# A change to a kernel

A Trainium2 kernel in raw Bass. Each change is traced through the code before it is run; then its result is given, and at the end why.

## The inputs

From the reference program:

~~~python
D_MODEL = 1024
BATCH = 1
SEQ = 1024
DEPTH = 1
SSD_HEADS = 8
SSD_HEAD_DIM = 64
SSD_INNER = SSD_HEADS * SSD_HEAD_DIM
SSD_GROUPS = 2
SSD_STATE = 128
SSD_CONV = 4
SSD_CHUNK = 128
SSD_XBC = SSD_INNER + 2 * SSD_GROUPS * SSD_STATE
DT_MIN = 0.001
DT_MAX = 0.1
MLA_HEADS = 8
MLA_NOPE = 64
MLA_ROPE = 32
MLA_QK = MLA_NOPE + MLA_ROPE
MLA_V = 64
MLA_Q_RANK = 256
MLA_KV_RANK = 128
MLA_INNER = MLA_HEADS * MLA_V
ROPE_THETA = 10000.0
ATTN_BLOCK = 128
MAX_POS_OFFSET = 4096
D_MIX = SSD_INNER + MLA_INNER
IN_SPLITS = (SSD_INNER, SSD_XBC, SSD_HEADS, MLA_Q_RANK, MLA_KV_RANK, MLA_ROPE)
D_IN_PROJ = sum(IN_SPLITS)
MOE_GROUPS = 4
MOE_EXPERTS_PER_GROUP = 8
MOE_EXPERTS = MOE_GROUPS * MOE_EXPERTS_PER_GROUP
MOE_TOP_K = 2
MOE_FF = 256
N_MOD = 6
EPS = 1e-6
kernel_name = "hymba_ssd_mla_hmoe_block"
~~~

The reference program's inputs, by name, type and shape:

~~~text
x: float32 [1, 1024, 1024]
c: float32 [1, 1024]
positions: int32 [1, 1024]
ada_w: float32 [1, 1024, 6144]
ada_b: float32 [1, 6144]
pre_norm_mix: float32 [1, 1024]
post_norm_mix: float32 [1, 1024]
pre_norm_ffn: float32 [1, 1024]
post_norm_ffn: float32 [1, 1024]
w_in: float32 [1, 1024, 1960]
conv_w: float32 [1, 4, 1024]
conv_b: float32 [1, 1024]
dt_bias: float32 [1, 8]
a_log: float32 [1, 8]
d_skip: float32 [1, 8]
ssd_norm: float32 [1, 512]
q_norm: float32 [1, 256]
w_uq: float32 [1, 256, 8, 96]
kv_norm: float32 [1, 128]
w_ukv: float32 [1, 128, 8, 128]
mla_out_norm: float32 [1, 512]
w_out: float32 [1, 1024, 1024]
w_group_router: float32 [1, 1024, 4]
b_group_router: float32 [1, 4]
w_expert_router: float32 [1, 1024, 32]
b_expert_router: float32 [1, 4, 8]
w_gate: float32 [1, 32, 1024, 256]
w_up: float32 [1, 32, 1024, 256]
w_down: float32 [1, 32, 256, 1024]
~~~

## The kernel

This version passes the check below. Parts that the changes do not touch are left out, as marked.

~~~python
import math
from contextlib import ExitStack
import numpy as np
import concourse.bass as bass
from concourse import mybir
F32 = mybir.dt.float32
BF16 = mybir.dt.bfloat16
I32 = mybir.dt.int32
ALU = mybir.AluOpType
ACT = mybir.ActivationFunctionType
AX_X = mybir.AxisListType.X
P = 128
# ... lines 13 to 18 left out
def hybrid_block(nc, x, c, positions, ada_w, ada_b, pre_norm_mix, post_norm_mix, pre_norm_ffn,
# ... lines 20 to 23 left out
    NT = T // P
    KC = D // P
# ... lines 26 to 41 left out
    NG, EPG = b_expert_router.shape[1:]
    E = NG * EPG
# ... lines 44 to 50 left out
    with ctx:
        def sem(name):
            return ctx.enter_context(nc.semaphore(name))
        at = [(nc.sbuf_base + 31) // 32 * 32]
# ... lines 55 to 59 left out
        ident = keep("ident", [P, P])
# ... lines 61 to 97 left out
        rstd = keep("rstd", [P, 8, NT])
# ... lines 99 to 101 left out
        rb_row = keep("rb_row", [P, NG + E])
# ... lines 103 to 105 left out
        HT = P // 2
        RING = 6
        NTILE = (E + 2 * T // HT) // 2
# ... lines 109 to 113 left out
        free_i = keep("free_i", [P, E], I32)
# ... lines 115 to 117 left out
        def place(name, off, shape, dt=F32):
            return nc.alloc_sbuf_tensor_at(name, shape, dt, offset=REGION + off)
        W_IN_B = KC * w_in.shape[2] * 4
        R_A = 0
# ... lines 122 to 124 left out
        R_U = R_Z + NT * IN_SSD * 4
# ... lines 126 to 178 left out
        SLIM = R_U + 8192
        slim = [place(f"slim{i}", SLIM + 256 * i, [P, NT, H]) for i in range(14)]
        dt_x, dt_abs, dt_e, dt_s, dt_z, dt_r, dt_m, dt_all, adt, acs, tot, dec_in, dec_out, dec_all = slim
        big = lambda name, off: place(name, off, [P, D])
        h2_T = place("h2_T", R_A + 81920, [P, KC, P])
        cat = big("cat", R_A + 86016)
        cat_T = [place(f"cat_T{i}", o, [P, KC, P]) for i, o in enumerate((R_A + 90112, R_S))]
        h2 = [big(f"h2_{i}", R_U + 4096 * i) for i in range(2)]
        x2 = [big(f"x2_{i}", R_S + 4096 * (i + 1)) for i in range(2)]
        y_sc = big("y_sc", R_S + 12288)
        h2_rows = nc.dram_tensor("h2_rows", [T, D], F32).ap()
        y_rows = nc.dram_tensor("y_rows", [2 * T, D], F32).ap()
        x2_rows = nc.dram_tensor("x2_rows", [T, D], F32).ap()
        mod_out = nc.dram_tensor("mod_out", [ada_w.shape[2] // (2 * D) - 1, 2 * D], F32).ap()
# ... lines 193 to 198 stand in the diff
        LANE = HT
        front = lambda name, off, shape: nc.alloc_sbuf_tensor_at(name, shape, F32, offset=FRONT + off)
        logits = front("logits", 0, [P, NT, NG + E])
        both = front("both", 1152, [P, NT, E])
        before = front("before", 2176, [P, NT, E])
        lm, cand = (front(f"lm{i}", 3200 + 128 * i, [P, E]) for i in range(2))
        g_max = front("top0", 3584, [P, NT])
        code = front("code", 3680, [P, 1])
        g_code, g_mask = (front(f"g_code{i}", 3712 + 32 * i, [P, NG]) for i in range(2))
        rev = front("rev", 3776, [P, E])
        rank, high, lane = (front(f"rank{i}", 3904 + 64 * i, [P, 2, NT]) for i in range(3))
        g_ex = front("g_ex", 4096, [P, NT, NG])
# ... lines 211 to 219 left out
        picked = place("picked", R_S + 20480, [P, 2, NT, E])
        prod = place("prod", R_S + 22528, [P, 2, NT, E])
        half_oh = place("half_oh", R_S + 12288, [P, 2, NT, 2 * NTILE])
        late = lambda name, i, shape: place(name, R_S + 4096 + 128 * i, shape)
        n_half, base_t, near32, incl, upto, off_row, off_hit = (late(f"late{i}", i, [P, E])[:, :] for i in range(7))
# ... lines 225 to 233 left out
        assert len(W_OFF) == RING and all(o % 32 == 0 for o in W_OFF) and E * 4 == 128
# ... lines 235 to 255 left out
        PS = ctx.enter_context(nc.psum_tensor("PS", [P, 8, HALF], F32))
        BANK = [PS[:, i, :] for i in range(8)]
# ... lines 258 to 262 left out
        NAMES = """c_loaded small_loaded masks_made x_loaded0 x_loaded1 x_loaded2 x_loaded3 x_loaded4 x_loaded5 x_loaded6 x_loaded7
            win_x_loaded0 win_x_loaded1 win_x_loaded2 win_x_loaded3 win_rest_loaded ada_loaded0 ada_loaded1 hs_dve win_hi_loaded
            first_loaded0 first_loaded1 first_loaded2 first_loaded3 first_loaded4 first_loaded5 first_loaded6 first_loaded7
            first_copied first_turned first_small ada_row_loaded rows_loaded c_ready ada_step acc_ready mod1_ready mod_rows_ready
            mod_summed sq_done rstd_done xn_done xT_done hT_act hT_dve unit_done unit_act unit_dve z_done z_read
            rest_done rest_read conv_done conv_silu consts_T consts_read angle_done trig_done c_sq_done
            w_up_loaded kpe_step kpe_spread cn_done cT_done cT_read rope_step kn_done kn_act kn_dve qn_done qn_act qn_dve
            kpeT_done kpe_act kpe_dve kpe_copied pad_zeroed qpe_done qpeT_done qpe_act qpe_dve v_done v_read
            qk_done max_done exp_done pT_done pT_dve pT_act pv_done inv_done o_copied oT_done o_read dt_pos dt_exp a_exp adt_done cums_done cums_read cums_exp ssd_xT ssd_cb ssd_rows
            ssd_diag ssd_off ssd_state ssd_cbm ssd_arg ssd_xd ssd_xsk ssd_m ssd_y1 ssd_prev ssd_b ssd_exp
            ssd_xds ssd_prevd ssd_y ssd_offr fold_pool fold_pe fold_dve w_out_loaded ssd_ysum y_sq_done cat_done catT_done catT_act catT_dve yo_done
            yo_sq y_out x_res_loaded0 x_res_loaded1 x2_done x2_sq h2_half h2_done h2_stored0 h2_stored1 h2T_done
            h2T_act h2T_dve lg_done lg_read w_r_loaded rt_both w_loaded0 w_loaded1 w_loaded2 w_loaded3 w_loaded4 w_loaded5 pool_step dve_step""".split()
        S = {n: sem(n) for n in NAMES}
        LATE = """tx_done tx_act tx_dve gu_done silu_done hid_done th_done th_read dn_done ye_act ye_dve ye_stored0
# ... lines 278 to 291 stand in the diff
        block_in = nc.Block()
        block = block_in.__enter__()
        ROW0 = 2 * D
        PARTS = ada_w.shape[2] // ROW0
        ada_v = ada_w[0].rearrange("(p k) n -> p k n", k=KC)
        first_v = ada_w[0][:, 0:ROW0].rearrange("(p k) (s q f) -> p k s q f", k=KC, s=2, q=NQ)
        win_v = w_in[0].rearrange("(k p) n -> p k n", p=P)
        XC0, XC1 = IN_SSD, IN_SSD + CH
        col = lambda v: v[0].rearrange("(p k) -> p k", k=v.shape[1] // P)
        rows = lambda v, n=P: v.partition_broadcast(n)
        def ada_place(n):
            return ada_later[n % 2], n % 2, (n - KC) // 2 + 1
# ... lines 304 to 315 left out
        def pe_rows(h):
            return slice(NOPE, QK) if h % 2 == 0 else slice(ROPE, NOPE)
        def nope_rows(h):
            return slice(h % 2 * NOPE, (h % 2 + 1) * NOPE)
# ... lines 320 to 324 left out
        def _(sp):
            def load_ada(n):
                part, k = n // KC, n % KC
# ... lines 328 to 330 left out
                sp.dma_start(buf[:, :], ada_v[:, k, part * ROW0:(part + 1) * ROW0]).then_inc(S[f"ada_loaded{i}"], 16)
            def load_x(t):
                sp.dma_start(x_in[t][:, :], x[0, t * P:(t + 1) * P, :]).then_inc(S[f"x_loaded{t}"], 16)
            def load_first(q, i):
                n, ks = 2 * q + i, slice(i * KC // 2, (i + 1) * KC // 2)
                for s_ in range(2):
                    sp.dma_start(ada_first[n][:, :, s_, :], first_v[:, ks, s_, q, :]).then_inc(S[f"first_loaded{n}"], 16)
            def load_win_x(q):
                ks = slice(q * KQ, (q + 1) * KQ)
# ... lines 340 to 349 left out
            for c0 in range(HALF, CH, CH // 4):
                c1 = c0 + CH // 4
                sp.dma_start(w_x[:, :, c0:c1], win_v[:, :, XC0 + c0:XC0 + c1]).then_inc(S["win_hi_loaded"], 16)
# ... lines 353 to 371 left out
            for part in range(PARTS - 1):
                sp.dma_start(mod_out[part].rearrange("(q n) -> q n", n=HALF), mod4[part][0:P:32, :]).then_inc(S["ada_row_loaded"], 16)
# ... lines 374 to 378 left out
            sp.dma_start(w_r[:, :, 0:NG], w_group_router[0].rearrange("(p k) n -> p k n", k=KC)).then_inc(S["w_r_loaded"], 16)
            sp.dma_start(w_r[:, :, NG:], w_expert_router[0].rearrange("(p k) n -> p k n", k=KC)).then_inc(S["w_r_loaded"], 16)
        pool_steps = [0]
        def inverse_root(pool, q, t, ready, value, n=1, done="rstd_done"):
            pool.wait_ge(ready, value)
            pool_steps[0] += 1
            pool.tensor_scalar(rstd[:, q:q + n, t], stat[:, q:q + n, t], EPS, None, ALU.add).then_inc(S["pool_step"], 1)
            pool.wait_ge(S["pool_step"], pool_steps[0])
            pool.tensor_tensor(rstd[:, q:q + n, t], rstd[:, q:q + n, t], minus_half[:, 0:n], ALU.pow)\
                .then_inc(S[done], 1)
        @block.gpsimd
        def _(pool):
# ... lines 391 to 403 left out
            pool.affine_select(out=ident[:, :], in_=ones[:, :], pattern=[[-1, P]], compare_op=ALU.is_equal,
# ... lines 405 to 417 left out
            for i, (part, v_) in enumerate(((0, post_norm_mix), (1, pre_norm_ffn), (1, post_norm_ffn))):
                for r in range(2):
                    c0 = (i == 2) * 2 + r
                    pool.dma_start(norm4[part][32 * c0:32 * (c0 + 1), :], rows(v_[0, r * HALF:(r + 1) * HALF], 32))\
# ... lines 422 to 455 left out
            pool.wait_ge(S["a_exp"], 1)
            link(pool.tensor_tensor(f(adt), f(dt_all), a_row[:, :].unsqueeze(1).to_broadcast([P, NT, H]), ALU.mult))
            pool.tensor_scalar(f(adt), f(adt), -1.0, None, ALU.mult).then_inc(S["adt_done"], 1)
            pool.wait_ge(S["w_r_loaded"], 32)
            pool.wait_ge(S["ada_row_loaded"], 16 * 4 * (PARTS - 1))
            for i, v in enumerate((B2, A2)):
                link(pool.tensor_tensor(fold[:, :, :], v[:, :].rearrange("p (j k) -> p k j", k=KC), ident[:, :].unsqueeze(1).to_broadcast([P, KC, P]), ALU.mult))
# ... lines 463 to 467 left out
            by_channel = lambda c0: modc[:, c0:c0 + KC].unsqueeze(2).to_broadcast([P, KC, NG + E])
            link(pool.tensor_tensor(fold_r[:, :, :], w_r[:, :, :], by_channel(0), ALU.mult))
# ... lines 470 to 473 left out
            pool.tensor_tensor(w_r[:, :, :], w_r[:, :, :], by_channel(KC), ALU.mult).then_inc(S["fold_pool"], 1)
        @block.scalar
        def _(act):
# ... lines 477 to 486 left out
            def raw_half(t):
                act.wait_ge(S["xT_done"], t + 1)
                act.activation(hT[:, 0:KC // 2, t * P:(t + 1) * P], BANK[t % 2 * 2].rearrange("p (k n) -> p k n", n=P), ACT.Copy)\
# ... lines 490 to 496 left out
            def unit_of(n):
                hh, ct = n // NCT, n % NCT
                act.wait_ge(S["unit_done"], n + 1)
                act.activation(xbc[:, ct, PAD + hh * HALF:PAD + (hh + 1) * HALF], BANK[4 + n % 4][:, :],
                               ACT.Copy).then_inc(S["unit_act"], 1)
# ... lines 502 to 517 left out
            act.dma_start(rb_row[:, 0:NG], rows(b_group_router[0])).then_inc(S["small_loaded"], 16)
            act.dma_start(rb_row[:, NG:], rows(b_expert_router[0].rearrange("g e -> (g e)"))).then_inc(S["small_loaded"], 16)
# ... lines 520 to 532 left out
            def latent_T(t):
                act.wait_ge(S["cT_done"], t + 1)
                cols, b = slice(t * P, (t + 1) * P), latent_bank(t)
                for k in range(QC):
                    act.activation(cT[:, k, cols], BANK[b][:, k * P:(k + 1) * P], ACT.Copy, scale=qn_col[:, k:k + 1])
                act.activation(cT[:, QC, cols], BANK[b][:, QC * P:RKC * P], ACT.Copy,
# ... lines 539 to 555 left out
            for hh in range(NH2):
                half = slice(hh * HALF, (hh + 1) * HALF)
                for p in range(PAIRS):
                    act.wait_ge(S["kn_done"], hh * PAIRS + p + 1)
                    act.activation(kT[2 * p][nope_rows(0), half], BANK[2 + p][nope_rows(0), :], ACT.Copy)\
# ... lines 561 to 563 left out
                for p in range(PAIRS):
# ... lines 565 to 567 left out
                    act.activation(qT[2 * p][nope_rows(0), half], BANK[2 + p][nope_rows(0), :], ACT.Copy, scale=SCALE)\
                        .then_inc(S["qn_act"], 1)
                if hh == 0:
                    for n in range(NH2):
                        act.wait_ge(S["kpeT_done"], n + 1)
                        act.activation(kT[0][pe_rows(0), n * HALF:(n + 1) * HALF], BANK[n][pe_rows(0), :], ACT.Copy)\
                            .then_inc(S["kpe_act"], 1)
                for t in range(hh * NT // 2, (hh + 1) * NT // 2):
                    act.wait_ge(S["v_done"], t + 1)
                    act.activation(v_sb[t][:, :, :], BANK[4 + t % 2].rearrange("p (h d) -> p h d", d=V), ACT.Copy)\
                        .then_inc(S["v_read"], 1)
                act.wait_ge(S["qpeT_done"], hh * NT // 2 + NT // 2)
                for j in (0, 2):
                    for g in range(2):
                        act.activation(qT[4 * g + j][pe_rows(j), half], BANK[6 + g][j * ROPE:(j + 1) * ROPE, :],
                                       ACT.Copy, scale=SCALE).then_inc(S["qpe_act"], 1)
            act.activation(a_row[:, :], a_row[:, :], ACT.Exp).then_inc(S["a_exp"], 1)
            for st in range(UNITS + 1):
# ... lines 586 to 588 left out
                if st < UNITS:
                    p, i, u = unit(st)
                    n, q, b = (i + 1) * P, st // (2 * QUAD), st % 2
                    act.wait_ge(S["max_done"], st + 1)
# ... lines 593 to 596 left out
                    act.activation(probs[b][:, 0:n], PS[:, 2 * b:2 * b + 2, :].rearrange("p a n -> p (a n)")[:, 0:n],
                                   ACT.Exp, bias=row_max[:, b:b + 1],
                                   accum_out=row_sum[:, q % 2, i % QUAD, u:u + 1]).then_inc(S["exp_done"], 1)
                if st >= 1 and unit(st - 1)[1] >= QUAD:
# ... lines 601 to 604 left out
                    act.activation(probsT[g % 4][:, HALF:n], BANK[5][:, 0:n - HALF], ACT.Copy).then_inc(S["pT_act"], 1)
        step_dve = [0]
        @block.vector
        def _(dve):
# ... lines 609 to 615 left out
            def normed(t):
                dve.wait_ge(S["rstd_done"], t + 1)
                dve.tensor_scalar(x_in[t][:, :], x_in[t][:, :], rstd[:, 0, t:t + 1], None, ALU.mult)\
# ... lines 619 to 623 left out
            def ada_chunk(n):
                part, k = n // KC, n % KC
                buf, i, loads = ada_place(n)
                dve.wait_ge(S[f"ada_loaded{i}"], 16 * loads)
                if k == 0:
                    if part > 1:
                        dve.wait_ge(S["mod_summed"], part - 1)
# ... lines 631 to 650 left out
            def first_scaled(q):
# ... lines 652 to 654 left out
                ks = slice(q * KQ, (q + 1) * KQ)
# ... lines 656 to 689 left out
            for o, quarter in ((sin_t, 0.0), (cos_t, 0.25)):
# ... lines 691 to 694 left out
                for part in (turn2, turn3):
                    link(dve.scalar_tensor_tensor(o[:, :, :], turn[:, :, :], -part, o[:, :, :], ALU.mult, ALU.add))
                link(dve.tensor_scalar(o[:, :, :], o[:, :, :], quarter * 2 * math.pi, 3.1415925, ALU.add, ALU.min))
                dve.tensor_scalar(o[:, :, :], o[:, :, :], -3.1415925, None, ALU.max).then_inc(S["angle_done"], 1)
            def add_bias_row(part):
                dve.wait_ge(S["ada_step"], (part + 1) * KC)
                dve.wait_ge(S["ada_row_loaded"], 16 * part)
                dve.tensor_tensor(acc[0:1, :], acc[0:1, :], ada_row[0:1, :], ALU.add).then_inc(S["acc_ready"], 1)
            def mod_rows(part):
                dve.wait_ge(S["rows_loaded"], 16 * 6)
                dve.wait_ge(S["mod_summed"], part)
                lo, hi = slice(0, P // 2), slice(P // 2, P)
                b, o, w = BANK[2], mod4[part - 1], norm4[part - 1]
                if part == 1:
# ... lines 709 to 746 left out
            def latent(t):
                dve.wait_ge(S["rstd_done"], NT + t + 1)
                cols = slice(t * P, (t + 1) * P)
                dve.tensor_scalar(c_n[:, 0:QC, cols], u2[:, t, 0:RQ].rearrange("p (n k) -> p k n", k=QC), rstd[:, 1, t:t + 1], None, ALU.mult)
                dve.tensor_scalar(c_n[:, QC, cols], u2[:, t, RQ:RQ + RKV], rstd[:, 2, t:t + 1], None, ALU.mult)\
# ... lines 752 to 788 left out
            for hh in range(NH2):
                half = slice(hh * HALF, (hh + 1) * HALF)
# ... lines 791 to 812 left out
            for st in range(UNITS + 5):
                if st < UNITS:
                    n, b = (unit(st)[1] + 1) * P, st % 2
                    dve.wait_ge(S["qk_done"], st + 1)
                    dve.tensor_reduce(row_max[:, b:b + 1], PS[:, 2 * b:2 * b + 2, :].rearrange("p a n -> p (a n)")[:, 0:n],
                                      AX_X, ALU.max, negate=True).then_inc(S["max_done"], 1)
# ... lines 819 to 823 left out
                    dve.tensor_copy(probsT[g % 4][:, 0:n], BANK[4][:, 0:n]).then_inc(S["pT_dve"], 1)
# ... lines 825 to 840 left out
        def _(pe):
            pe.wait_ge(S["masks_made"], 1)
            def x_T(t):
# ... lines 844 to 847 left out
                for k in range(KC):
                    last = pe.transpose(BANK[t % 2 * 2 + k // 4][:, k % 4 * P:(k % 4 + 1) * P], x_in[t][:, k * P:(k + 1) * P], ident[:, :])
# ... lines 850 to 861 left out
            def first_turn(q):
                pe.wait_ge(S["first_copied"], q + 1)
                pe.transpose(BANK[1 if q else 5][:, 0:P], mod_rows4[q][:, :], ident[:, :]).then_inc(S["first_turned"], 1)
            def warm(n):
                for _ in range(n):
                    pe.matmul(BANK[6][:, 0:P], ident[:, :], ones[:, :], start=True, stop=True)
# ... lines 868 to 874 left out
            pe.transpose(BANK[7][:, 0:3 * KC], first_rows[:, :], ident[0:3 * KC, 0:3 * KC]).then_inc(S["first_turned"], 1)
# ... lines 876 to 879 left out
            def mod_sum(part):
                pe.wait_ge(S["acc_ready"], part)
                if part == 1:
                    pe.wait_ge(S["hT_act"], NT)
                    pe.wait_ge(S["hT_dve"], NT)
                else:
                    pe.wait_ge(S["mod_rows_ready"], part - 1)
# ... lines 887 to 914 left out
            for n in range(4, NH2 * NCT):
                if n == 4:
# ... lines 917 to 920 left out
                    pe.transpose(BANK[0][:, 0:m], conv_rows[:, :], ident[0:m, 0:m])
                    pe.transpose(BANK[0][:, P:P + NT], pos_f[:, :], ident[0:NT, 0:NT]).then_inc(S["consts_T"], 1)
# ... lines 923 to 929 left out
            def latent_T(t):
# ... lines 931 to 935 left out
                for k in range(RKC):
                    last = pe.transpose(BANK[latent_bank(t)][:, k * P:(k + 1) * P], c_n[:, k, t * P:(t + 1) * P], ident[:, :])
# ... lines 938 to 976 left out
            def turned_query_pe(t):
# ... lines 978 to 981 left out
                for g in range(2):
                    last = pe.transpose(BANK[6 + g][:, t % 4 * P:(t % 4 + 1) * P], q_pe[t % 2][:, g * P:(g + 1) * P], ident[:, :])
                last.then_inc(S["qpeT_done"], 1)
            for hh in range(NH2):
# ... lines 986 to 993 left out
                if hh == 0:
                    pe.wait_ge(S["kpe_spread"], 1)
                    pe.wait_ge(S["cT_read"], NT)
                    for n in range(NH2):
                        for j in range(4):
                            last = pe.transpose(BANK[n][:, j * P:(j + 1) * P],
                                                k_rep[:, n * 4 + j, :, :].rearrange("p a d -> p (a d)"), ident[:, :])
# ... lines 1001 to 1028 left out
            for st in range(UNITS + 5):
                if st < UNITS:
# ... lines 1031 to 1036 left out
                    if st >= 2:
                        pe.wait_ge(S["exp_done"], st - 1)
                    for c0 in range(0, (i + 1) * P, HALF):
                        c1 = min(c0 + HALF, (i + 1) * P)
                        pe.matmul(BANK[2 * b + c0 // HALF][:, 0:c1 - c0], qT[h][0:depth(h), i * P:(i + 1) * P],
                                  kT[h][0:depth(h), c0:c1], start=True, stop=c1 < (i + 1) * P)
                    pe.matmul(BANK[2 * b + i // 4][:, i % 4 * P:(i % 4 + 1) * P], ident_b[:, :], causal_b[:, :],
                              start=False, stop=True).then_inc(S["qk_done"], 1)
# ... lines 1045 to 1059 left out
                if 1 <= st <= UNITS:
                    g, i = st - 1, unit(st - 1)[1]
                    pe.wait_ge(S["exp_done"], g + 1)
# ... lines 1063 to 1066 left out
                    for j in range(i + 1):
                        last = pe.transpose(BANK[4 + j // 4][:, j % 4 * P:(j % 4 + 1) * P],
                                            probs[g % 2][:, j * P:(j + 1) * P], ident[:, :])
                    last.then_inc(S["pT_done"], 1)
                for q in range(GROUPS):
                    if st == last_unit(q) + 4:
                        pe.wait_ge(S["o_copied"], q + 1)
                        for c in range(QUAD):
                            last = pe.transpose(BANK[6 + q % 2][:, c * P:(c + 1) * P], o_sb[q % 2][:, c * P:(c + 1) * P], ident[:, :])
# ... lines 1076 to 1096 left out
        EB = NG
# ... lines 1098 to 1104 left out
        def steps(eng, run):
            eng.wait_ge(S["pairs_made"], 1)
            n_steps = eng.snap(eng.value_load(free_i[0:1, E - 1:E], min_val=1, max_val=NTILE))
# ... lines 1108 to 1117 left out
        with nc.Block() as block:
            @block.sync
            def _(sp):
# ... lines 1121 to 1134 left out
                sp.dma_start(acs_rows.rearrange("c (h l) -> (c h) l", l=P), acs_T[:, :]).then_inc(S["acs_out"], 16)
                sp.wait_ge(S["acs_out"], 16)
# ... lines 1137 to 1168 left out
                sp.wait_ge(S["lg_done"], NT)
                load_down(sp, 5, 5)
                def landed(e):
                    for part in "wud":
                        sp.wait_ge(S[f"{part}_loaded{e % RING}"], 16 * (e // RING + 1))
                        sp.sem_inc(S[f"{part}_ready"], 1)
# ... lines 1175 to 1183 left out
                for e in range(RING, E):
# ... lines 1185 to 1195 left out
                landed(E - 2)
                landed(E - 1)
                used = last_step(E - RING + 2)
# ... lines 1199 to 1204 left out
                more = sp.snap(last_step(E - 1))
# ... lines 1206 to 1214 left out
                for h in range(D // HALF):
                    sp.wait_ge(S["o_done"], NT + h)
                    cols = slice(h * HALF, (h + 1) * HALF)
# ... lines 1218 to 1220 left out
            def _(pool):
# ... lines 1222 to 1257 left out
                pool.wait_ge(S["idx_read"], 1)
                gather(pool, 0)
                gather(pool, 1)
                def scatter(n):
                    b = n % 2
                    if n == 0:
                        pool.wait_ge(S["dst_read"], 1)
# ... lines 1265 to 1284 left out
            def _(pe):
# ... lines 1286 to 1291 left out
                pe.matmul(BANK[5][:, 0:NG + E], ones[:, :], fold_r[:, 0, :], start=True, stop=True).then_inc(S["fold_pe"], 1)
                def busy(bank, n):
                    for _ in range(n):
                        pe.matmul(BANK[bank][:, 0:P], ident[:, :], ones[:, :], start=True, stop=True)
# ... lines 1296 to 1307 left out
                def turned(ch):
                    if ch:
                        pe.wait_ge(S["ssd_prev"], ch)
                    for j in range(NX):
                        last = pe.transpose(BANK[0][:, j * P:(j + 1) * P], chan(j, ch), ident[:, :])
# ... lines 1313 to 1316 left out
                    for g in range(G):
                        pe.transpose(BANK[1][:, g * P:(g + 1) * P], chan(NX + g, ch), ident[:, :])
# ... lines 1319 to 1349 left out
                def cat_T_of(t):
# ... lines 1351 to 1359 left out
                    for k in range(KC):
                        last = pe.transpose(BANK[4 + k // 4][:, k % 4 * P:(k % 4 + 1) * P], cat[:, k::KC], ident[:, :])
# ... lines 1362 to 1376 left out
                        last = pe.matmul(BANK[out_bank(t) + j], cat_T[t % 2][:, k, :],
                                         w_out_sb[:, k, j * HALF:(j + 1) * HALF], start=(k == 0), stop=(k == KC - 1))
                        if m == 2 * KC - 1:
                            last.then_inc(S["yo_done"], 1)
                def h2_T_of(t):
                    pe.wait_ge(S["x2_done"], t + 1)
                    pe.wait_ge(S["catT_act"], min(t + 3, NT))
                    pe.wait_ge(S["catT_dve"], min(t + 3, NT))
                    if t:
                        pe.wait_ge(S["lg_read"], t)
                    for k in range(KC):
                        last = pe.transpose(BANK[4 + k // 4][:, k % 4 * P:(k % 4 + 1) * P], x2[t % 2][:, k::KC], ident[:, :])
# ... lines 1389 to 1394 stand in the diff
                        if k == KC // 2:
                            pe.wait_ge(S["h2T_act"], t + 1)
                        last = pe.matmul(BANK[4][:, 0:NG + E], h2_T[:, k, :], w_r[:, k, :], start=(k == 0), stop=(k == KC - 1))
                    last.then_inc(S["lg_done"], 1)
                for t in range(-3, NT):
                    if t == -2 or t == -1:
                        busy(7, 6)
                    if tile(t + 2):
                        diagonal(t + 2)
                    if t == -1:
                        busy(7, 4)
                    if tile(t + 3):
                        turned(t + 3)
                        decay_rows(t + 3, 0)
                    if t == -2:
                        busy(7, 7)
                    if t == -1:
                        cat_T_of(0)
# ... lines 1413 to 1421 stand in the diff
                        pe.wait_ge(S["cums_read"], 2)
                        busy(7, 5)
                    if tile(t + 3):
                        decay_rows(t + 3, 1)
                    if tile(t + 1):
                        project(t + 1, 4, 8)
# ... lines 1428 to 1436 stand in the diff
                        project(t + 1, 12, 14)
                    if 0 <= t < NT - 2:
                        h2_T_of(t)
                    if tile(t + 1):
                        project(t + 1, 14, 16)
                pe.wait_ge(S["rt_both"], NT - 1)
                pe.matmul(BANK[2][:, 0:(NT - 1) * E], tri_lt[:, :], both[:, 0:NT - 1, :].rearrange("p t e -> p (t e)"), start=True, stop=False)
                pe.matmul(BANK[2][:, 0:(NT - 1) * E], ones[:, :], before[:, 0:NT - 1, :].rearrange("p t e -> p (t e)"), start=False, stop=True)\
                    .then_inc(S["rank_early"], 1)
                pe.wait_ge(S["y_out"], NT - 1)
                for j in range(D // HALF):
                    pe.matmul(BANK[6 + j], ident[:, :], B2[:, j * HALF:(j + 1) * HALF], start=True, stop=False)
                busy(3, 10)
                h2_T_of(NT - 1)
                route(NT - 1)
                pe.wait_ge(S["h2_scaled"], 1)
                for j in range(D // HALF):
                    last = pe.matmul(BANK[6 + j], h2_diag[:, :], y_sc[:, j * HALF:(j + 1) * HALF], start=False, stop=True)
                last.then_inc(S["h2_sum"], 1)
                busy(5, 2)
                for b in (2, 3):
                    pe.matmul(BANK[b][:, 0:E], ones[:, :], before[:, NT - 1, :], start=True, stop=False)
                pe.wait_ge(S["rt_both"], NT)
                pe.matmul(BANK[2][:, 0:E], ones[:, :], both[:, NT - 1, :], start=False, stop=True).then_inc(S["counts_done"], 1)
                pe.matmul(BANK[3][:, 0:E], tri_lt[:, :], both[:, NT - 1, :], start=False, stop=True).then_inc(S["ranks_done"], 1)
                busy(5, 14)
                pe.wait_ge(S["h2_done"], NT)
                for i, (j, t0, t1) in enumerate(SLOT_PARTS):
                    pe.wait_ge(S["slots_done"], i + 1)
                    pe.wait_ge(S["lanes_scaled"], j + 1)
# ... lines 1467 to 1469 left out
                last.then_inc(S["idx_done"], 1)
                busy(5, 24)
                def tokens_T(n, lower):
                    if lower:
                        pe.wait_ge(S[f"xg_loaded{n % 2}"], 16 * (n // 2 + 1))
                    for k in range(KC // 2) if lower else range(KC // 2, KC):
                        last = pe.transpose(BANK[k // 4][:, k % 4 * P:(k % 4 + 1) * P], x_g[n % 2][:, k::KC], ident[:, :])
# ... lines 1477 to 1479 left out
                def gate_up(n, w):
# ... lines 1481 to 1487 left out
                    for s_ in range(2):
# ... lines 1489 to 1492 left out
                        for k in range(KC):
# ... lines 1494 to 1496 left out
                            for u in range(2):
                                rows_ = slice(u * HT, (u + 1) * HT)
# ... lines 1499 to 1501 left out
                def hidden_T(n):
                    if n:
                        pe.wait_ge(S["th_read"], FC * n)
                    for k in range(FC):
                        pe.wait_ge(S["hid_done"], FC * n + k + 1)
                        pe.transpose(BANK[HID_BANK[k]][:, 0:P], hid[n % 2][:, k, :], ident[:, :]).then_inc(S["th_done"], 1)
                def down(n, w):
# ... lines 1509 to 1516 left out
                    for j in range(D // HALF):
                        for k in range(FC):
                            if j == 0 and k:
                                pe.wait_ge(S["th_read"], FC * n + k + 1)
                            for u in range(2):
                                rows_ = slice(u * HT, (u + 1) * HT)
# ... lines 1523 to 1554 left out
            def _(act):
# ... lines 1556 to 1559 left out
                def b_of(ch):
# ... lines 1561 to 1563 left out
                    act.activation(b_tok[ch % 2][:, :], BANK[1][:, 0:G * P], ACT.Copy).then_inc(S["ssd_b"], 1)
# ... lines 1565 to 1579 left out
                def cat_half(t):
# ... lines 1581 to 1583 left out
                    for k in range(KC // 2):
                        last = act.activation(cat_T[t % 2][:, k, :], BANK[4][:, k * P:(k + 1) * P], ACT.Copy, scale=cat_gain[:, k:k + 1])
                    last.then_inc(S["catT_act"], 1)
                def out_square(t):
                    act.wait_ge(S["yo_done"], t + 1)
                    act.wait_ge(S["y_sq_done"], min(2 * (t + 2), 2 * NT))
                    if t:
                        act.wait_ge(S["x2_sq"], t)
                    act.activation(junk[:, :], PS[:, out_bank(t):out_bank(t) + 2, :].rearrange("p a n -> p (a n)"),
                                   ACT.Square, scale=D ** -0.5, accum_out=stat[:, 5, t:t + 1]).then_inc(S["yo_sq"], 1)
                def x2_square(t):
                    act.wait_ge(S["x2_done"], t + 1)
                    act.wait_ge(S["yo_sq"], t + 1)
                    act.wait_ge(S["y_sq_done"], min(2 * (t + 3), 2 * NT))
                    act.activation(junk[:, :], x2[t % 2][:, :], ACT.Square, scale=D ** -0.5,
                                   accum_out=stat[:, 6, t:t + 1]).then_inc(S["x2_sq"], 1)
# ... lines 1600 to 1613 stand in the diff
                        y_squares(t + 2)
                    if tile(t):
                        x2_square(t)
                    if tile(t + 3):
                        exp_of(t + 3, 0)
                        exp_of(t + 3, 1)
                    if t == -2:
                        y_squares(0)
                    if tile(t + 2) and t >= -1:
# ... lines 1623 to 1628 stand in the diff
                        last = act.activation(lane_v[:, j, t, :], lane_oh[:, j, t, :], ACT.Copy, scale=v_tab[:, j, t:t + 1])
                    last.then_inc(S["lanes_scaled"], 1)
                    if j == 0:
                        act.wait_ge(S["h2_sum"], 1)
                        act.wait_ge(S["h2_stored1"], 16 * (NT // 2 - 1))
                        act.activation(h2[1][:, :], PS[:, 6:8, :].rearrange("p a n -> p (a n)"), ACT.Copy).then_inc(S["h2_done"], 1)
                act.wait_ge(S["route_act"], 1)
                act.activation(g_ex[:, :, :], g_ex[:, :, :], ACT.Exp).then_inc(S["router_exp"], 1)
                act.wait_ge(S["route_act"], 2)
                act.activation(e2[:, :], e2[:, :], ACT.Exp).then_inc(S["router_exp"], 1)
                def tx(n):
                    b = n % 2
# ... lines 1641 to 1643 left out
                    act.activation(xg_T[b][:, 0:KC // 2, :], BANK[0].rearrange("p (k n) -> p k n", n=P), ACT.Copy)\
# ... lines 1645 to 1651 left out
                def y_of(n):
# ... lines 1653 to 1656 left out
                    act.activation(y_e[b][:, 0:HALF], BANK[5], ACT.Copy).then_inc(S["ye_act"], 1)
                def source(n):
                    w = slot_of(act, 2 * n + 1)
                    return w, act.value_load(pair_i[2 * n + 1:2 * n + 2, 1:2], min_val=1, max_val=E)
                def nearer(n, w, need):
# ... lines 1662 to 1665 left out
                    act.activation(near_gu[:, 0, 0:half], w[:, 0:half], ACT.Copy).then_inc(S["near_half"], 1)
                    act.activation(near_gu[:, 0, half:], w[:, half:2 * half], ACT.Copy).then_inc(S["near_gu_act"], 1)
                    act.wait_ge(S["u_ready"], need)
                    act.sem_inc(S["u_here"], 1)
                def nearer_down(n, w, need):
                    act.wait_ge(S["d_ready"], need)
                    act.sem_inc(S["d_here"], 1)
                    if n:
                        act.wait_ge(S["dn_done"], n)
                    act.activation(near_dn[0][:, :], w[:, 2 * KC * FF + 0 * D:2 * KC * FF + 1 * D], ACT.Copy).then_inc(S["near_dn_act"], 1)
# ... lines 1676 to 1693 left out
                def scaled(t):
                    act.wait_ge(S[f"yg_loaded{t}"], 16)
                    act.activation(y_sum[t][:, :], y_g[t][:, 0, :], ACT.Copy, scale=wts[:, 0, t:t + 1])\
# ... lines 1697 to 1710 left out
            def _(dve):
# ... lines 1712 to 1725 left out
                dve.tensor_tensor(rb_row[:, :], BANK[5][:, 0:NG + E], rb_row[:, :], ALU.add).then_inc(S["fold_dve"], 1)
# ... lines 1727 to 1785 left out
                def joined(t):
# ... lines 1787 to 1789 left out
                    dve.tensor_scalar(cat[:, 0:IN_SSD], zs[:, t, :], rstd[:, 3, t:t + 1], None, ALU.mult)
                    dve.tensor_scalar(cat[:, IN_SSD:], y_mla[:, t, :], rstd[:, 4, t:t + 1], None, ALU.mult)\
# ... lines 1792 to 1799 left out
                def scaled_out(t):
                    dve.wait_ge(S["rstd_yo"], t + 1)
                    yb = PS[:, out_bank(t):out_bank(t) + 2, :].rearrange("p a n -> p (a n)")
                    dve.scalar_tensor_tensor(y_sc[:, :], yb, rstd[:, 5, t:t + 1], G1[:, :], ALU.mult, ALU.mult)\
                        .then_inc(S["y_out"], 1)
                def x2_of(t):
                    dve.wait_ge(S["y_out"], t + 1)
                    dve.wait_ge(S[f"x_res_loaded{t % 2}"], 16 * (t // 2 + 1))
                    dve.tensor_tensor(x2[t % 2][:, :], y_sc[:, :], x2[t % 2][:, :], ALU.add).then_inc(S["x2_done"], 1)
                def h2_of(t):
                    dve.wait_ge(S["rstd_x2"], t + 1)
                    if t >= 2:
                        dve.wait_ge(S[f"h2_stored{t % 2}"], 16 * (t // 2))
                    dve.scalar_tensor_tensor(h2[t % 2][:, :], x2[t % 2][:, :], rstd[:, 6, t:t + 1], A2[:, :], ALU.mult, ALU.mult)\
                        .then_inc(S["h2_half"], 1)
                def shifted(t):
                    dve.wait_ge(S["h2_half"], t + 1)
                    dve.tensor_tensor(h2[t % 2][:, :], h2[t % 2][:, :], B2[:, :], ALU.add).then_inc(S["h2_done"], 1)
# ... lines 1818 to 1830 stand in the diff
                    lg = logits[:, t, 0:NG]
                    link(dve.tensor_reduce(g_max[:, t:t + 1], lg, AX_X, ALU.max))
                    link(dve.scalar_tensor_tensor(g_code[:, :], lg, g_max[:, t:t + 1], rev[:, 0:NG], ALU.is_equal, ALU.mult))
                    link(dve.tensor_reduce(code[:, :], g_code[:, :], AX_X, ALU.max))
                    link(dve.tensor_scalar(g_mask[:, :], g_code[:, :], code[:, :], NEG, ALU.is_lt, ALU.mult))
                    link(dve.tensor_tensor(lm[:, :].rearrange("p (g e) -> p g e", e=EPG), logits[:, t, EB:].rearrange("p (g e) -> p g e", e=EPG),
                                           g_mask[:, :].unsqueeze(2).to_broadcast([P, NG, EPG]), ALU.add))
                    link(dve.max(top8[:, t, :], lm[:, :]))
                    link(dve.max_index(at8[:, :], top8[:, t, :], lm[:, :]))
                    link(dve.tensor_copy(cand[:, 0:2], at8[:, 0:2]))
                    for j in range(2):
                        ins = dve.tensor_scalar(picked[:, j, t, :], iota_row[:, 0:E], cand[:, j:j + 1], None, ALU.is_equal)
# ... lines 1843 to 1848 left out
                def own_rank(t0, t1, b):
                    n = t1 - t0
                    rk = BANK[b][:, 0:n * E].rearrange("p (t e) -> p t e", e=E)
# ... lines 1852 to 1855 left out
                def own_lane(t0, t1):
                    r, hi, lo = (v[:, :, t0:t1] for v in (rank, high, lane))
                    link(dve.tensor_scalar(hi, r, HT / 2 - 0.5, FAR * HT, ALU.subtract, ALU.add))
                    link(dve.scalar_tensor_tensor(lo, hi, FAR * HT, r, ALU.subtract, ALU.subtract, reverse1=True))
                EARLY_T = NT - 1
                def lanes(j):
                    dve.tensor_tensor(lane_oh[:, j, 0:EARLY_T, :], iota_row[:, 0:LANE].unsqueeze(1).to_broadcast([P, EARLY_T, LANE]),
                                           lane[:, j, 0:EARLY_T].unsqueeze(2).to_broadcast([P, EARLY_T, LANE]), ALU.is_equal)\
                        .then_inc(S["lanes_made"], 1)
# ... lines 1865 to 1867 left out
                for t in range(-3, NT):
# ... lines 1869 to 1897 left out
                    if tile(t + 3):
                        arg_of(t + 3, 1)
                        masked(t + 3, 0)
                    if tile(t + 2) and t >= -1:
                        cat_half(t + 2)
                    if tile(t + 3):
                        masked(t + 3, 1)
                    if 0 < t + 3 < NT:
                        y_off(t + 3)
                    if 0 <= t + 3 < NT - 1:
                        state_of(t + 3)
                    if t == -2:
# ... lines 1910 to 1915 stand in the diff
                    if 1 <= t < NT - 1:
                        if t == 1:
                            dve.wait_ge(S["rev_made"], 1)
                        choose(t - 1)
                    if 0 <= t < NT - 2:
                        h2T_half(t)
                    if t == NT - 2:
                        logits_of(t)
                        choose(t)
                def mark(ins):
                    step_dve[0] += 1
                    ins.then_inc(S["dve_step"], 1)
# ... lines 1928 to 1933 left out
                dve.tensor_scalar(h2_diag[:, :], ident[:, :], rstd[:, 6, NT - 1:NT], None, ALU.mult).then_inc(S["h2_scaled"], 1)
# ... lines 1935 to 1941 left out
                dve.wait_ge(S["counts_done"], 1)
                halves = mark(dve.tensor_scalar(n_half, BANK[2][:, 0:E], 1.0, 1.0 / HT, ALU.max, ALU.mult))
                dve.wait_ge(S["ranks_done"], 1)
                for j in range(2):
                    hits = mark(dve.tensor_tensor(prod[:, j, NT - 1, :], picked[:, j, NT - 1, :], BANK[3][:, 0:E], ALU.mult))
# ... lines 1947 to 1954 left out
                upper = mark(dve.tensor_scalar(hi, r, HT / 2 - 0.5, FAR * HT, ALU.subtract, ALU.add))
# ... lines 1956 to 1958 left out
                lower = mark(dve.scalar_tensor_tensor(lo, hi, FAR * HT, r, ALU.subtract, ALU.subtract, reverse1=True))
                after(based)
                of_base = mark(dve.tensor_tensor(prod[:, :, :, :].rearrange("p j t e -> p (j t) e"), picked[:, :, :, :].rearrange("p j t e -> p (j t) e"),
                                                 base_t.unsqueeze(1).to_broadcast([P, 2 * NT, E]), ALU.mult))
# ... lines 1963 to 1966 left out
                link(dve.scalar_tensor_tensor(flat2(half_j), flat2(high), 1.0 / HT, flat2(base_j), ALU.mult, ALU.add))
                dve.wait_ge(S["h2_done"], NT)
                for j, t0, t1 in SLOT_PARTS:
                    dve.tensor_tensor(half_oh[:, j, t0:t1, :], iota_row[:, 0:2 * NTILE].unsqueeze(1).to_broadcast([P, t1 - t0, 2 * NTILE]),
                                      half_j[:, j, t0:t1].unsqueeze(2).to_broadcast([P, t1 - t0, 2 * NTILE]), ALU.is_equal)\
                        .then_inc(S["slots_done"], 1)
                dve.wait_ge(S["idx_done"], 1)
# ... lines 1974 to 1976 left out
                dve.tensor_scalar(idx_i[:, :], put_i[:, :], 1, 2 * T - 1, ALU.logical_shift_right, ALU.bitwise_and).then_inc(S["idx_read"], 1)
                dve.tensor_scalar(dst_i[:, :], put_i[:, :], 4 * T - 1, None, ALU.bitwise_and).then_inc(S["dst_read"], 1)
                dve.tensor_tensor(g_ex[:, :, :], logits[:, :, 0:NG], wide(g_max, NG), ALU.subtract).then_inc(S["route_act"], 1)
                dve.tensor_tensor(e2[:, :], top8[:, :, 1], top8[:, :, 0], ALU.subtract).then_inc(S["route_act"], 1)
# ... lines 1981 to 1986 left out
                link(dve.tensor_scalar(he_f, he_f, float(E - 1), None, ALU.min))
                link(dve.scalar_tensor_tensor(off_hit, iota_row[:, 0:E], he_f, off_row, ALU.is_equal, ALU.mult))
# ... lines 1989 to 1995 left out
                dve.wait_ge(S["router_exp"], 2)
# ... lines 1997 to 2028 left out
                def nearer(n, w):
                    dve.wait_ge(S["u_here"], n + 1)
# ... lines 2031 to 2033 left out
                def nearer_down(n, w):
                    dve.wait_ge(S["d_here"], n + 1)
# ... lines 2036 to 2057 left out
                for n, t in enumerate(PE_TILES):
                    last = dve.tensor_tensor(w_diag[:, 2 * n:2 * n + 2, :], ident[:, :].unsqueeze(1).to_broadcast([P, 2, P]),
# ... lines 2060 to 2066 left out
                for t in range(NT):
# ... lines 2068 to 2071 left out
                    dve.scalar_tensor_tensor(y, pe_sum(t) if t in PE_TILES else y, rstd[:, 7, t:t + 1], G2[:, :], ALU.mult, ALU.mult)\
# ... lines 2073 to 2076 left out
                    for h in range(1 if t < NT - 1 else D // HALF):
                        cols = slice(0, D) if t < NT - 1 else slice(h * HALF, (h + 1) * HALF)
# ... lines 2079 to 2099 left out
~~~

## The check

Each version is built for the chip and then run in the instruction-level simulator with its race detector on. The run must end, and the outputs must be finite and agree with the reference within bounds. A version can fail by a data race, a semaphore race, a deadlock, NaN or inf, wrong values, a read of memory that it has not written, or a refusal by the build. The simulator fills memory that was never written with NaN and refuses most reads of bytes that still belong to an earlier tile.

## Change 1, to the kernel above

~~~diff
--- before.py
+++ after.py
@@ -193,6 +193,9 @@
         acs_rows = nc.dram_tensor("acs_rows", [NT, H * P], F32).ap()
         acs_T = place("acs_T", SLIM, [NH, P])
         PE_ROWS = 2
+        NL = NG + E
+        lgT = place("lgT", SLIM + 512, [P, P])
+        two_id = place("two_id", SLIM + 14 * 256 + 4 * KC * NL, [P, NL])
         w_r = place("w_r", SLIM + 14 * 256, [P, KC, NG + E])
         fold = place("fold", R_U + 4096, [P, KC, P])
         fold_r = place("fold_r", R_U + 4096, [P, KC, NG + E])
@@ -278,14 +281,14 @@
             ye_stored1 w_ready tx_half x2_stored0 x2_stored1 x2_back near_half near_gu_act near_gu_dve near_dn_act near_dn_dve pair_step pairs_made xg_loaded0 xg_loaded1 ya_scaled ysum_done ysum_sq o_scaled o_done o_stored yg_loaded0 yg_loaded1 yg_loaded2
             yg_loaded3 yg_loaded4 yg_loaded5 yg_loaded6 yg_loaded7 moe_stored w_diag ysum_pe
             rstd_y rstd_yo rstd_x2 rank_early rev_made gate_done u_loaded0 u_loaded1 u_loaded2 u_loaded3 u_loaded4 u_loaded5
-            d_loaded0 d_loaded1 d_loaded2 d_loaded3 d_loaded4 d_loaded5 u_ready d_ready u_here d_here router_exp route_act ranks_done slots_done idx_done idx_read dst_read lanes_made lanes_scaled x2T_half counts_done h2_scaled h2_sum acs_out rows_here0 rows_here1""".split()
+            d_loaded0 d_loaded1 d_loaded2 d_loaded3 d_loaded4 d_loaded5 u_ready d_ready u_here d_here router_exp route_act ranks_done slots_done idx_done idx_read dst_read lanes_made lanes_scaled x2T_half counts_done h2_scaled h2_sum acs_out lgT_done lgT_read rows_here0 rows_here1""".split()
         EARLY = """x_loaded0 x_loaded1 win_x_loaded0 win_rest_loaded ada_loaded0 ada_loaded1 first_loaded2 ada_row_loaded
             first_loaded0 first_loaded1 first_loaded3 first_loaded4 first_loaded5 first_loaded6 first_loaded7 first_copied first_turned
             c_ready ada_step acc_ready mod1_ready mod_rows_ready mod_summed sq_done xn_done xT_done hT_act
             hT_dve unit_done unit_act unit_dve z_done z_read rest_done rest_read conv_done conv_silu consts_T
             consts_read kpe_step kpe_spread cn_done cT_done cT_read rope_step kn_done kn_act kn_dve qn_done qn_act qn_dve
             kpeT_done kpe_act kpe_dve kpe_copied pad_zeroed qpe_done qpeT_done qpe_act qpe_dve v_done v_read w_up_loaded trig_done c_sq_done angle_done
-            x_loaded2 x_loaded3 x_loaded4 x_loaded5 x_loaded6 x_loaded7 win_x_loaded1 win_x_loaded2 win_x_loaded3 qk_done max_done exp_done
+            a_exp w_r_loaded x_loaded2 x_loaded3 x_loaded4 x_loaded5 x_loaded6 x_loaded7 win_x_loaded1 win_x_loaded2 win_x_loaded3 qk_done max_done exp_done
             pT_done pT_dve pT_act pv_done oT_done""".split()
         S.update({new: S[old] for new, old in zip(LATE, EARLY, strict=False)})
         assert len(LATE) <= len(EARLY)
@@ -1389,6 +1392,19 @@
                         if k == KC // 2 - 1:
                             last.then_inc(S["x2T_half"], 1)
                     last.then_inc(S["h2T_done"], 1)
+                def route_halves(t):
+                    pe.wait_ge(S["h2T_dve"], t + 1)
+                    pe.wait_ge(S["h2T_act"], t + 1)
+                    if t:
+                        pe.wait_ge(S["lgT_read"], t)
+                    for k in range(KC // 2):
+                        for u in range(2):
+                            last = pe.matmul(BANK[4][u * HT:u * HT + NL, 0:P], w_r[:, u * KC // 2 + k, :], h2_T[:, u * KC // 2 + k, :],
+                                             start=(k == 0), stop=(k == KC // 2 - 1))
+                    last.then_inc(S["lgT_done"], 1)
+                def turned_logits(t):
+                    pe.wait_ge(S["lgT_read"], t + 1)
+                    pe.matmul(BANK[4][:, P:P + NL], lgT[:, :], two_id[:, :], start=True, stop=True).then_inc(S["lg_done"], 1)
                 def route(t):
                     pe.wait_ge(S["h2T_dve"], t + 1)
                     for k in range(KC):
@@ -1413,9 +1429,11 @@
                         busy(7, 4)
                         pe.wait_ge(S["w_out_loaded"], 16)
                     if 1 <= t < NT - 1:
-                        route(t - 1)
+                        route_halves(t - 1)
                     if tile(t + 1):
                         project(t + 1, 0, 4)
+                    if 1 <= t < NT - 1:
+                        turned_logits(t - 1)
                     if t == NT - 2:
                         h2_T_of(t)
                     if t == -3:
@@ -1428,9 +1446,11 @@
                     if tile(t + 2) and t >= -1:
                         cat_T_of(t + 2)
                     if t == NT - 2:
-                        route(t)
+                        route_halves(t)
                     if tile(t + 1):
                         project(t + 1, 8, 12)
+                    if t == NT - 2:
+                        turned_logits(t)
                     if tile(t + 3):
                         states(t + 3)
                     if tile(t + 1):
@@ -1600,14 +1620,24 @@
                 def h2T_half(t):
                     act.wait_ge(S["h2T_done"], t + 1)
                     if t:
-                        act.wait_ge(S["lg_done"], t)
+                        act.wait_ge(S["lgT_done"], t)
                     act.activation(h2_T[:, KC // 2:, :], BANK[5].rearrange("p (k n) -> p k n", n=P), ACT.Copy)\
                         .then_inc(S["h2T_act"], 1)
+                def logits_copied(t):
+                    act.wait_ge(S["lgT_done"], t + 1)
+                    if t:
+                        act.wait_ge(S["lg_done"], t)
+                    for u in range(2):
+                        part = slice(u * HT, u * HT + NL)
+                        last = act.activation(lgT[part, :], BANK[4][part, 0:P], ACT.Copy)
+                    last.then_inc(S["lgT_read"], 1)
                 for t in range(-3, NT):
                     if tile(t):
                         out_square(t)
                     if tile(t + 3):
                         b_of(t + 3)
+                    if 1 <= t < NT - 1:
+                        logits_copied(t - 1)
                     if t == -1:
                         cat_half(0)
                     if tile(t + 2) and t >= -1:
@@ -1623,6 +1653,8 @@
                         cat_half(t + 2)
                     if tile(t):
                         h2T_half(t)
+                    if t == NT - 2:
+                        logits_copied(t)
                 for j in range(2):
                     act.wait_ge(S["lanes_made"], j + 1)
                     for t in range(NT - 1):
@@ -1818,13 +1850,14 @@
                 def h2T_half(t):
                     dve.wait_ge(S["x2T_half"], t + 1)
                     if t:
-                        dve.wait_ge(S["lg_done"], t)
+                        dve.wait_ge(S["lgT_done"], t)
                     dve.tensor_copy(h2_T[:, 0:KC // 2, :], BANK[4].rearrange("p (k n) -> p k n", n=P))\
                         .then_inc(S["h2T_dve"], 1)
                 def logits_of(t):
                     dve.wait_ge(S["lg_done"], t + 1)
                     dve.wait_ge(S["rstd_x2"], t + 1)
-                    dve.scalar_tensor_tensor(logits[:, t, :], BANK[4][:, 0:NG + E], rstd[:, 6, t:t + 1], rb_row[:, :], ALU.mult, ALU.add)\
+                    c0 = P if t < NT - 1 else 0
+                    dve.scalar_tensor_tensor(logits[:, t, :], BANK[4][:, c0:c0 + NL], rstd[:, 6, t:t + 1], rb_row[:, :], ALU.mult, ALU.add)\
                         .then_inc(S["lg_read"], 1)
                 def choose(t):
                     dve.wait_ge(S["lg_read"], t + 1)
@@ -1910,6 +1943,8 @@
                         joined(0)
                     if t == -1:
                         dve.memset(before[:, 0, :], 0.0)
+                        dve.memset(lgT[:, :], 0.0)
+                        dve.tensor_tensor(two_id[:, :], ident[:, 0:NL], ident[:, HT:HT + NL], ALU.add)
                         for j in range(2):
                             dve.tensor_scalar(v_tab[:, j, :], tok_id[:, :], 2.0, float(1 + j), ALU.mult, ALU.add)
                         dve.tensor_scalar(rev[:, :], iota_row[:, 0:E], -1.0, 64.0, ALU.mult, ALU.add).then_inc(S["rev_made"], 1)
~~~

### Trace

1. The hunks, in order.
- Allocation: `NL` = 4+32 = 36; `lgT` [128,128] fp32 at SLIM+512; `two_id` [128,36] after `w_r`.
- Semaphores: `lgT_done`, `lgT_read` join LATE; `a_exp`, `w_r_loaded` join EARLY.
- PE: `route_halves` writes bank 4, columns 0:128, partitions 0:36 and 64:100; `turned_logits` writes bank 4, columns 128:164.
- PE loop: each `route` for tiles 0..6 becomes the pair, with a `project` slice between.
- ACT: `h2T_half` waits `lgT_done`; `logits_copied` moves bank 4 to `lgT`.
- DVE: `h2T_half` waits `lgT_done`; `logits_of` reads columns from P, or from 0 for the last tile; one memset and one add fill `lgT` and `two_id` at t == -1.

2. SBUF bytes. A slim tile is 8·8·4 = 256 bytes. `acs_T` takes SLIM..SLIM+512, `lgT` SLIM+512..1024. These are slots 2 and 3, `dt_e` and `dt_s`. `w_r` is 8·36·4 = 1152 bytes from SLIM+3584, so it ends at SLIM+4736, and `two_id` ends at SLIM+4880. `fold`, `fold_r` and `h2` end by R_U+8192 = SLIM. No printed tile overlaps. The tenants above `w_r`, and the late uses of `dt_e` and `dt_s`, lie in lines left out.

3. Does the LATE/EARLY zip still fit? LATE: 12 names on its first line, 24 on the next (36), then 8 (44), 12 (56), and the last line has 28, giving 84. EARLY: 8, 9 (17), 10 (27), 11 (38), 13 (51), 15 (66), then 14 (80), then 5, giving 85. The assertion 84 <= 85 holds. Names from 67 shift: `router_exp` gets `a_exp`, `route_act` gets `w_r_loaded`, `lgT_done` gets `pT_done`, `lgT_read` gets `pT_dve`; `rows_here0` and `rows_here1` keep `pT_act` and `pv_done`.

4. Are the two new EARLY members finished by the changeover? `pool.wait_ge(S["a_exp"], 1)` and `pool.wait_ge(S["w_r_loaded"], 32)` take all the printed increments: one activation and two DMAs of 16. Both waits stand before Pool's wait on `ada_row_loaded`, itself already an EARLY name. A changeover placed safely after that wait is therefore after these two as well. The clearing code is left out.

5. `route_halves` arithmetic. `u * KC // 2 + k` gives 0..3 for u=0 and 4..7 for u=1, so each k is used once. Stationary `w_r[:, k, :]` is [128,36], moving is [128,128], output [36,128] fp32 in 512 of the bank's 2048 bytes per partition. Output partitions start at 0 and 64, both allowed column positions; 36 columns from 64 end at 100.

6. Two accumulation groups are open at once in bank 4: does one start clear the other's bits? The Trainium skill's PSUM page limits the clear to the bank in the quadrants written. Group 0 covers quadrants 0 and 1, group 1 quadrants 2 and 3. They are disjoint, so both sums survive.

7. `turned_logits` computes `lgT.T @ two_id`. `two_id[k, n]` is 1 for k = n and for k = 64+n. Token m gets lgT[n,m] + lgT[64+n,m], the two half sums. Rows 36..63 and 100..127 of `lgT` meet zero weights, but NaN there would spread; `dve.memset(lgT[:, :], 0.0)` prevents that. Both add inputs start at partition 0 of `ident`; both ACT copies keep source and destination on the same partitions.

8. Is the memset ordered before ACT's partial writes and PE's read? Chain for tile 0: memset and add on DVE at t=-1; `h2T_half(0)` on DVE at t=0 increments `h2T_dve`; `route_halves(0)` waits for 1; `lgT_done`; ACT copy; `lgT_read`; `turned_logits(0)`. DVE's queue is strict FIFO and the next op starts after the pipe empties unless unheld, so completion of the much later tensor_copy follows the memset; many waits lie between, and DVE itself waits `x2T_half`. Closed.

9. Bank 4 handoffs, tile 0 at t=1. PE waits `h2T_dve` >= 1, `h2T_act` >= 1, writes, `lgT_done`=1. ACT waits 1, reads the bank, `lgT_read`=1. PE waits 1, writes columns 128:164, `lg_done`=1. DVE waits 1, reads, `lg_read`=1. `h2_T_of(1)` waits `lg_read` 1 before overwriting. So PE, ACT and DVE take turns on the bank. `cat_T_of(t+2)` also writes bank 4 after this; its first waits are left out, but any order it keeps after `logits_of(t-1)` now covers ACT's read too.

10. Middle trip, t=3: `route_halves(2)` needs `lgT_read` >= 2; `logits_copied(2)` needs `lgT_done` >= 3 and `lg_done` >= 2, which guards `lgT` from being overwritten while `turned_logits(1)` reads it. `h2T_half(3)` on both engines needs `lgT_done` >= 3, so all matmuls reading `h2_T` for tile 2 have finished.

11. Last trips. At t=6: `route_halves(5)`, `turned_logits(5)`, `h2_T_of(6)`, `route_halves(6)`, `turned_logits(6)`. `lgT_done` and `lgT_read` end at 7. ACT runs `logits_copied(5)` early and `logits_copied(6)` after `h2T_half(6)`. At t=7 both `h2T_half(7)` waits need 7. The old `route(7)` writes columns 0:36, increments `lg_done` to 8, and `c0 = 0` matches. SP's wait for NT is met.

12. Could the new ACT leg deadlock? ACT reaches `logits_copied(t-1)` after `out_square(t)` and `b_of(t+3)`. The former needs `yo_done` t+1, from PE trip t-1, and its own earlier squares. The latter copies bank 1, written by `turned(t+3)`, which precedes `route_halves(t-1)` in PE's trip t. On PE, `project(t+1, 0, 4)` now stands ahead of `lg_done`. It uses `cat_T(t+1)`, copied in trip t-1. Whether it also waits for a DVE output placed after `logits_of(t-1)` is in lines left out; no cycle appears in the printed ones.

13. At t=6, PE's `turned_logits(6)` waits on ACT after `h2T_half(6)` and `x2_square(6)`; those need `h2T_done` 7, `x2_done` 7 and squares, all upstream of `route_halves(6)`. `project(7, 8, 12)` between them feeds nothing that ACT needs there.

14. Weighing. Counts, bank turns, zeroing and the two-identity sum all hold. The riskiest new access is PE reading all of `lgT` beside ACT's partial rewrites, closed by the memset and by `act.wait_ge(S["lg_done"], t)`. The residual risks are an unseen tenant of the new bytes and an unseen wait in `project`. The forecast is a pass.

Verdict before the run: it passes the check (chance of passing: 77 in 100).

### Result

The version passed the check.

## Why change 1 passed

A near version failed with a data race:

~~~text
PsumBankConflict: PSUM bank conflict (core 0): PE WRITE(PS) and the earlier PE WRITE(PS) both use PSUM bank 4, partitions 0-31, and nothing orders them: the earlier instruction is PE instruction #1563 and engine PE is only synchronized with PE instructions through #1558. PSUM collision: two Tensor Engine matmuls from different row tiles (stationary operands at SBUF partitions 0 and 64, tiling mode 64x128) write the same PSUM bank quadrant (partitions 0-127 and 0-127) without ordering. The PE array runs different row tiles of one tiling mode concurrently; on trn2 this is NRT error 1004 (PSUM_COLLISION) at 4 or more fp32 columns per matmul and silently wrong sums at 1-2 columns.
[cut]
~~~

From that version to this one:

~~~diff
--- before.py
+++ after.py
@@ -195,5 +195,6 @@
         PE_ROWS = 2
         NL = NG + E
-        lgT = place("lgT", SLIM, [P, P])
+        lgT = place("lgT", SLIM + 512, [P, P])
+        two_id = place("two_id", SLIM + 14 * 256 + 4 * KC * NL, [P, NL])
         w_r = place("w_r", SLIM + 14 * 256, [P, KC, NG + E])
         fold = place("fold", R_U + 4096, [P, KC, P])
@@ -1404,8 +1405,5 @@
                 def turned_logits(t):
                     pe.wait_ge(S["lgT_read"], t + 1)
-                    for u in range(2):
-                        part = slice(u * HT, u * HT + NL)
-                        last = pe.matmul(BANK[4][:, P:P + NL], lgT[part, :], ident[part, part], start=(u == 0), stop=(u == 1))
-                    last.then_inc(S["lg_done"], 1)
+                    pe.matmul(BANK[4][:, P:P + NL], lgT[:, :], two_id[:, :], start=True, stop=True).then_inc(S["lg_done"], 1)
                 def route(t):
                     pe.wait_ge(S["h2T_dve"], t + 1)
@@ -1946,4 +1944,6 @@
                     if t == -1:
                         dve.memset(before[:, 0, :], 0.0)
+                        dve.memset(lgT[:, :], 0.0)
+                        dve.tensor_tensor(two_id[:, :], ident[:, 0:NL], ident[:, HT:HT + NL], ALU.add)
                         for j in range(2):
                             dve.tensor_scalar(v_tab[:, j, :], tok_id[:, :], 2.0, float(1 + j), ALU.mult, ALU.add)
~~~

The weak place is the second bank-4 step, which adds two half sums kept on different partitions of `lgT`. The near version added them with two matmuls, `lgT[part, :]` with `part` starting at 0 and at 64, both into `BANK[4][:, P:P + NL]`. Its message gives "stationary operands at SBUF partitions 0 and 64, tiling mode 64x128", both writing partitions 0-127 of bank 4; those are this pair, the only PE instructions that the diff above changes. The rule stands in the message and in the Trainium skill's PSUM page: different row tiles of one tiling mode may not write one bank quadrant at the same time, and software must order them.

Here `pe.matmul(BANK[4][:, P:P + NL], lgT[:, :], two_id[:, :], start=True, stop=True)` contracts all 128 rows, so there is one row tile and one write. `two_id` has ones at rows n and 64+n, which does the addition inside that matmul.

The full height brings in 56 rows that ACT never writes; `dve.memset(lgT[:, :], 0.0)` makes them finite.

`route_halves` is also safe: each half contracts 128 partitions, and its outputs at partitions 0 and 64 are column tiles in disjoint quadrants, which that page allows in one bank.

On a chip. No chip run of this version is shown, and a pass in the simulator leaves that open.

The trace in hindsight. Step 7 decided it: the single product with `two_id` and the zeroed rows. It settled values and NaN but did not ask about row tiles, the hazard the near run shows; step 6 tested only whether one group's start clears the other's bits. Step 14 chose the partial rewrite of `lgT` as the riskiest access, not this one.

Step 2, "No printed tile overlaps", is false: `lgT` covers 512 bytes at SLIM+512, which are `dt_e` and `dt_s`, as the same step had said. The simulator pass shows no conflict there or with a tenant of `two_id`, and no stall in `project`, the doubts of steps 2 and 12. The counts of 84 and 85 names recount correctly. Steps 2, 4, 9 and 12 leaned on left-out lines.

To carry over. When a change splits a contraction over SBUF partition halves and sums both into one PSUM bank, check the start partitions of the stationary operands: two row tiles of one tiling mode must not write one bank quadrant unordered. If it is one full-height matmul instead, check that every unused row is written with finite values.
